# A change to a kernel

A Trainium2 kernel in Tile. Each change is traced through the code before it is run; then its result is given, and at the end why.

## The inputs

From the reference program:

~~~python
D_MODEL = 1024
BATCH = 1
SEQ = 2048
DEPTH = 1
DEC_BATCH = 1
DEC_SEQ = 32
PAST_LEN = 1024
CHUNK = 64
N_HEADS = 8
N_KV = 2
HEAD_DIM = 128
ATT_W = N_HEADS * HEAD_DIM
KV_W = N_KV * HEAD_DIM
ROT_FRAC = 4
ROPE_THETA = 500000.0
IDX_HEADS = 8
IDX_DIM = 64
TOPK_MAX = 256
CONV_W = 3
CONV_DIM = D_MODEL
Q_BLOCK = 128
EPS = 1e-6
SPLIT_SIZES = (ATT_W, KV_W, KV_W, ATT_W, IDX_HEADS * IDX_DIM, IDX_DIM, IDX_HEADS,
               CONV_DIM, CONV_DIM, CONV_DIM, CONV_DIM, D_MODEL, D_MODEL)
PROJ_W = 4 * ATT_W // 2 + 2 * KV_W + IDX_HEADS * IDX_DIM + IDX_DIM + IDX_HEADS + 4 * CONV_DIM + 2 * D_MODEL
kernel_name = "hybrid_streaming_dsa_shortconv_step"
_drawn_inputs = setup_inputs
def setup_inputs(seed: int = 0) -> dict:
    key = jax.random.key(seed)
    ks = jax.random.split(key, 20)
    f = jnp.float32
    nrm = lambda k, shape, s: jax.random.normal(k, shape, f) * s
    return {
        "x_prompt": nrm(ks[0], (BATCH, SEQ, D_MODEL), 1.0),
        "x_sample": nrm(ks[1], (DEC_BATCH, DEC_SEQ, D_MODEL), 1.0),
        "cache_k": nrm(ks[2], (DEC_BATCH, PAST_LEN, N_KV, HEAD_DIM), 1.0),
        "cache_v": nrm(ks[3], (DEC_BATCH, PAST_LEN, N_KV, HEAD_DIM), 1.0),
        "cache_idx_k": nrm(ks[4], (DEC_BATCH, PAST_LEN, IDX_DIM), 1.0),
        "state_conv": nrm(ks[5], (DEC_BATCH, CONV_W - 1, CONV_DIM), 1.0),
        "c_prompt": nrm(ks[6], (BATCH, D_MODEL), 1.0),
        "c_sample": nrm(ks[7], (DEC_BATCH, D_MODEL), 1.0),
        "w_ada": nrm(ks[8], (D_MODEL, 3 * D_MODEL), 0.5 * D_MODEL ** -0.5),
        "b_ada": nrm(ks[9], (3 * D_MODEL,), 0.01),
        "norm_g": 1.0 + nrm(ks[10], (D_MODEL,), 0.02),
        "w_in": nrm(ks[11], (D_MODEL, PROJ_W), D_MODEL ** -0.5),
        "q_norm_g": 1.0 + nrm(ks[12], (HEAD_DIM,), 0.02),
        "k_norm_g": 1.0 + nrm(ks[13], (HEAD_DIM,), 0.02),
        "conv_w": nrm(ks[14], (CONV_W, CONV_DIM), CONV_W ** -0.5),
        "w_pa": nrm(ks[15], (ATT_W, D_MODEL), ATT_W ** -0.5),
        "w_pb": nrm(ks[16], (CONV_DIM, D_MODEL), CONV_DIM ** -0.5),
        "w_out": nrm(ks[17], (D_MODEL, D_MODEL), D_MODEL ** -0.5),
    }
def setup_inputs(seed=0):
    import zlib
    import numpy as np
    out = dict(_drawn_inputs(seed))
    spreads = {}
    factors = {'cache_k': 7.457,
     'cache_v': 5.783,
     'cache_idx_k': 6.604,
     'state_conv': 2.8,
     'b_ada': 2.865,
     'q_norm_g': 8.0,
     'k_norm_g': 2.766}
    for name, (base, spread) in spreads.items():
        noise = np.random.default_rng([zlib.crc32(name.encode()), seed]).standard_normal(out[name].shape)
        drawn = base * np.exp(spread * noise) if base else spread * noise
        out[name] = __import__('jax').numpy.asarray(drawn.astype(out[name].dtype))
    for name, factor in factors.items():
        out[name] = (out[name] * factor).astype(out[name].dtype)
    return out
~~~

## The kernel

This version passes the check below. Parts that the changes do not touch are left out, as marked.

~~~python
import math
from contextlib import ExitStack
import numpy as np
import concourse.bass as bass
import concourse.tile as tile
from concourse import mybir
from concourse._compat import with_exitstack
F32 = mybir.dt.float32
F32R = mybir.dt.float32r
BF16 = mybir.dt.bfloat16
I32 = mybir.dt.int32
AF = mybir.ActivationFunctionType
# ... lines 13 to 16 left out
P = 128
D = 1024
KT = 8
# ... lines 20 to 27 left out
TB = 352
# ... lines 29 to 32 left out
TAKEN = -3.3e38
HUGE = 3.0e38
ROUNDS = 11
LATE = 4000
DVE_EVERY = 3
AHEAD = 3
EARLY = 300
FAST = 1.06
WAIT = 6.0
CQ, CK, CV, CZA, CQI, CKI, CWI = 0, 1024, 1280, 1536, 2560, 3072, 3136
CU, CBG, CCG, CZB, CGA, CGB = 3144, 4168, 5192, 6216, 7240, 8264
FCOL = (CCG, CU, CGA, CGB, CZB, CBG, CZA)
PAIRS = []
for _u in range(KT // 2):
    PAIRS += [("gg", _u, 2 * KT + _u), ("q", 2 * _u, 7 * KT + 2 * _u)]
for _ct in range(KT):
    _z = _ct // 2 % 2 + 4 * (_ct // 4)
    _mid = ("za", _z, 6 * KT + _z) if _ct % 2 else ("gg", KT // 2 + _ct // 2, 2 * KT + KT // 2 + _ct // 2)
# ... lines 51 to 58 stand in the diff
    for _c, _w in _cols:
        for _a in range(0, _w, P):
            TOFF[_c + _a] = _o
            _o += KT * min(P, _w - _a)
TCOLS = _o
SUMS_AT = (1, 4, 7, 10, 12, 15, 18, 20, 23, 26, 29, 32, 35)
class Env:
    def __init__(self, **kw):
        self.__dict__.update(kw)
def cuts(n, unit=P, most=4):
    k = n // unit
    parts = []
    m = -(-k // most)
    for i in range(m):
        parts.append((k // m + (1 if i < k % m else 0)) * unit)
    out, o = [], 0
    for w in parts:
        out.append((o, w))
        o += w
    return out
def weave(main, side, fast):
    tm = float(sum(c for c, _ in main)) or 1.0
    ts_ = float(sum(c for c, _ in side)) or 1.0
    done, j, acc = 0.0, 0, 0.0
    for c, f in main:
        f()
        done += c / tm
        while j < len(side) and (acc + 0.5 * side[j][0]) / ts_ <= done * fast:
            acc += side[j][0]
            side[j][1]()
            j += 1
    while j < len(side):
        side[j][1]()
        j += 1
@with_exitstack
def body(ctx, tc, x_prompt, x_sample, cache_k, cache_v, cache_idx_k, state_conv, c_prompt, c_sample,
# ... lines 95 to 97 left out
    V, S, G, T = nc.vector, nc.scalar, nc.gpsimd, nc.tensor
# ... lines 99 to 101 left out
    def nm(s):
        uid[0] += 1
        return f"{s}_{uid[0]}"
# ... lines 105 to 109 left out
    cp = ctx.enter_context(tc.tile_pool(name="cp", bufs=1))
# ... lines 111 to 146 left out
    wi = cp.tile([P, 17, 8], F32, name="wi")
# ... lines 148 to 162 left out
    def rsqrt_mean(dst, ss, n, width, tmp):
        V.tensor_scalar(tmp, ss, 1.0 / n, EPS, ALU.mult, ALU.add)
        G.tensor_tensor(dst, tmp, half[:tmp.shape[0], :width], ALU.pow)
    def split(hi, lo, src, eng=None):
        S.copy(hi, src)
        (eng or V).tensor_tensor(lo, src, hi.bitcast(F32), ALU.subtract)
    convw = vecs[:, 32:56].rearrange("p (j k) -> p j k", j=3)
    def idx_key(env, dst, off, src, n):
        d2 = env.small()
        G.tensor_copy(d2[:n, 0:64], src)
        G.tensor_copy(d2[:n, 64:128], src)
        def rest():
            pt = env.pst.tile([P, 512], F32, name=nm("pt"), tag="pt")
            T.transpose(pt[:, :n], d2[:n, :128], ident[:n, :n])
            hi = env.fp.tile([P, P], F32R, name=nm("kh"), tag="kh", bufs=1)
            S.copy(hi[:, :n], pt[:, :n])
            S.copy(dst[0:64, off:off + n], pt[0:64, :n])
            V.tensor_tensor(dst[64:128, off:off + n], pt[64:128, :n], hi[64:128, :n].bitcast(F32), ALU.subtract)
        return rest
    def index_steps(env, b, full):
# ... lines 183 to 189 left out
        steps = []
        def prep(g):
# ... lines 192 to 203 left out
            split(qh[:, :, :n], ql[:, :, :n], pt[:, :, :n])
            st["q", g] = qh, ql
        def head_weights():
# ... lines 207 to 209 left out
            for g in range(2):
                V.tensor_tensor(dw[:NS, P * g:P * g + P].rearrange("p (h q) -> p h q", h=4), ident[:NS, :NS].unsqueeze(1).to_broadcast([NS, 4, NS]),
                                wi[:NS, b, 4 * g:4 * g + 4].unsqueeze(2).to_broadcast([NS, 4, NS]), ALU.mult)
                T.transpose(pt[:, NS * g:NS * g + NS], dw[:NS, P * g:P * g + P], ident[:NS, :NS])
            V.tensor_copy(wt, pt[:, :2 * NS])
        def four(o, w):
# ... lines 216 to 218 left out
            for g in range(2):
                qh, ql = [x.rearrange("p h q -> p (h q)") for x in st["q", g]]
                pi = pst.tile([P, 512], F32, name=nm("pi"), tag="pt")
                T.matmul(pi[:, :w], qh, keys[:, o:o + w], start=True, stop=False)
                T.matmul(pi[:, :w], ql, keys[:, o:o + w], start=False, stop=True)
                r = small()
                S.activation(r[:, :w], pi[:, :w], AF.Relu)
                rs.append(r)
            st["r", o] = rs
        def summed(o, w):
            pi = psi.tile([P, 512], F32, name=nm("pi"), tag="pi")
            for g, r in enumerate(st.pop(("r", o))):
                T.matmul(pi[:NS, :w], st["w16"][:, NS * g:NS * g + NS], r[:, :w], start=(g == 0), stop=(g == 1))
            V.tensor_copy(st["sc"][:NS, o:o + w], pi[:NS, :w])
        def score(h, o, w):
# ... lines 234 to 238 left out
            pi = psi.tile([P, 512], F32, name=nm("pi"), tag="pi") if st["n"] % 3 == 0 else pst.tile([P, 512], F32, name=nm("pi"), tag="pt")
            T.matmul(pi[:n, :w], qh[:, h % 4, :n], keys[:, o:o + w], start=True, stop=False)
            T.matmul(pi[:n, :w], ql[:, h % 4, :n], keys[:, o:o + w], start=False, stop=True)
            S.activation(pi[:n, :w], pi[:n, :w], AF.Relu)
            if h == 0:
                V.tensor_scalar(sc[:n, o:o + w], pi[:n, :w], wi[:n, b, h:h + 1], None, ALU.mult)
            else:
                V.scalar_tensor_tensor(sc[:n, o:o + w], pi[:n, :w], wi[:n, b, h:h + 1], sc[:n, o:o + w], ALU.mult, ALU.add)
# ... lines 247 to 260 left out
        first = (0.7, lambda: prep(0))
# ... lines 262 to 273 left out
        if full:
            steps.insert(0, first)
# ... lines 276 to 285 left out
        def bracket():
# ... lines 287 to 290 left out
            S.activation(ga[:n, :l0], sc[:n, :l0], AF.Copy, accum_out=w[:n, 0:1])
            S.activation(ga[:n, :l0], sc[:n, :l0], AF.Square, accum_out=w[:n, 1:2])
            close()
            S.activation(ga[:n, :L], sc[:n, :L], AF.Sign, accum_out=w[:n, 56:57])
            S.activation(ga[:n, :L], ga[:n, :L], AF.Square, accum_out=w[:n, 57:58])
            G.tensor_scalar(w[:n, 2:4], w[:n, 0:2], 1.0 / l0, None, ALU.mult)
            G.tensor_tensor(w[:n, 4:5], w[:n, 2:3], w[:n, 2:3], ALU.mult)
            G.tensor_tensor(w[:n, 4:5], w[:n, 3:4], w[:n, 4:5], ALU.subtract)
            G.tensor_scalar(w[:n, 4:5], w[:n, 4:5], 0.0, None, ALU.max)
            G.tensor_tensor(w[:n, 5:6], w[:n, 4:5], rowc[:n, 1:2], ALU.pow)
# ... lines 301 to 304 left out
        def bisect(i):
            w = st["w"]
            t = w[:n, 6:7]
            if i % DVE_EVERY:
                S.activation(st["low"][:n, :L], st["sc"][:n, :L], AF.Sign, bias=t, scale=-1.0, accum_out=w[:n, 7:8])
# ... lines 310 to 314 left out
        def pick():
            w, sc, low = st["w"], st["sc"], st["low"]
            hi = w[:n, 9:10]
            V.tensor_tensor(hi, w[:n, 6:7], w[:n, 16 + ROUNDS:17 + ROUNDS], ALU.add)
            count(w[:n, 10:11], hi)
# ... lines 320 to 342 left out
            G.tensor_scalar(w[:n, 15:16], r, -4.0, None, ALU.add)
            G.tensor_tensor(w[:n, 15:16], w[:n, 15:16], w[:n, 15:16], ALU.mult)
            G.tensor_scalar(w[:n, 15:16], w[:n, 15:16], 16.5, None, ALU.is_gt)
            G.tensor_tensor(w[:n, 15:16], w[:n, 15:16], nz, ALU.mult)
            G.tensor_tensor(flag[:n], flag[:n], w[:n, 15:16], ALU.add)
# ... lines 348 to 353 left out
            S.activation(mb[:n, :L], low[:n, :L], AF.Copy, bias=NEG, scale=-NEG)
# ... lines 355 to 362 left out
        return first, steps, rest
    def differences(x, o, keep=lambda i: i):
        for d, p, q in ((o[0], x[0][1], x[0][0]), (o[1], x[1][1], x[0][1]), (o[2], x[1][1], o[0]), (o[3], x[1][0], o[2])):
            keep(G.tensor_tensor(d, p, q, ALU.subtract))
    def sample_pieces(src, dst, to, r0):
# ... lines 368 to 370 left out
        for k in range(2):
            G.tensor_copy(o[:, :, 2 * k:2 * k + 2, :], x[:, :, k, :, :])
# ... lines 373 to 375 left out
    def sample_steps(env):
        steps = []
        def group(g):
# ... lines 379 to 397 left out
            def logits(c):
# ... lines 399 to 405 left out
                S.copy(kt_[:, :n], pt[:, :n])
# ... lines 407 to 410 left out
            def softmax():
                w = st["w"]
                V.tensor_scalar(w[:, 3:4], w[:, 2:3], w[:, 6:7], -1.0, ALU.mult, ALU.mult)
                S.activation(st["s"], st["s"], AF.Exp, bias=w[:, 3:4], scale=w[:, 6:7], accum_out=w[:, 4:5])
                V.reciprocal(w[:, 5:6], w[:, 4:5])
                st["po"] = env.psi.tile([P, 512], F32, name=nm("po"), tag="pi")
            def weigh(c):
# ... lines 418 to 426 left out
                S.copy(p_[:m, :nj * P], pt[:m, :nj * P])
# ... lines 428 to 430 left out
            def close():
# ... lines 432 to 436 left out
                S.copy(a[:, 0:P], po[:, 0:P])
                V.tensor_tensor(a[:, 0:P], a[:, 0:P], po[:, P:2 * P], ALU.mult)
                store(a_s, a[:, 0:P].rearrange("p (h q) -> p h q", h=4))
            def gate():
# ... lines 441 to 443 left out
                G.tensor_tensor(z[:, 0:P], z[:, 0:P], z[:, P:2 * P], ALU.mult)
# ... lines 445 to 459 left out
    pst = pix.enter_context(tc.tile_pool(name="pst", bufs=2, space=PSUM))
    psi = pix.enter_context(tc.tile_pool(name="psi", bufs=1, space=PSUM))
# ... lines 462 to 470 left out
    def acc():
        return psm.tile([P, 512], F32, name=nm("pm"), tag="pm")
    with ExitStack() as p1:
        xp = p1.enter_context(tc.tile_pool(name="xp", bufs=1))
        wp = p1.enter_context(tc.tile_pool(name="wp", bufs=1))
# ... lines 476 to 482 left out
        def ada_load(i):
            src = w_ada[i].rearrange("p (k c) -> p k c", k=KT)
            k = ADA.index(i)
            if k == 7:
                ws = [xtile().rearrange("p (k c) -> p k c", k=4) for _ in range(2)]
# ... lines 488 to 507 left out
        def ada(i, pm, ws, hi, lo, pa):
            if hi is None:
                for kt in range(KT):
                    w = ws[0][:, kt, :] if len(ws) == 1 else ws[kt // 4][:, kt % 4, :]
                    T.matmul(pa[:4, :256], cs[:, kt, :].bitcast(F32), w, start=(kt == 0), stop=(kt == KT - 1))
            else:
                split(hi, lo, ws[0])
                for kt in range(KT):
                    T.matmul(pa[:4, :256], cs[:, kt, :], hi[:, kt, :], start=(kt == 0), stop=False)
                    T.matmul(pa[:4, :256], cs[:, kt, :], lo[:, kt, :], start=False, stop=(kt == KT - 1))
            row = ip.tile([P, 4, 2, 64], F32, name=nm("row"), tag="qd", bufs=2).rearrange("p a b c -> p (a b c)")
            V.tensor_copy(row[:4, :256], pa[:4, :256])
            for f in range(2):
                o = (i * 2 + f) * 4
                T.transpose(pm[:, o:o + 4], row[:4, f * P:(f + 1) * P], ident[:4, :4])
        def ada_bias(pm, f0, f1):
            pv_ = pm[:, 4 * f0:4 * f1].rearrange("p (f v) -> p f v", v=4)
            V.tensor_tensor(mod[:, f0:f1, :], pv_[:, :, 0:2], vecs[:, f0:f1].unsqueeze(2).to_broadcast([P, f1 - f0, 2]), ALU.add)
            V.tensor_tensor(mod[:, f0:f1, :], pv_[:, :, 2:4], mod[:, f0:f1, :], ALU.add)
# ... lines 527 to 533 stand in the diff
            V.tensor_copy(vecs, pt[:, :96])
            ct = small()[:, :16]
            S.activation(ct, vecs[:, 56:72], AF.Tanh, scale=0.5)
            V.scalar_tensor_tensor(ct, ct, 1.0, vecs[:, 56:72], ALU.add, ALU.mult)
            V.tensor_scalar(ct, ct, 0.5, None, ALU.mult)
            V.tensor_scalar(cg, ct.rearrange("p (v k) -> p v k", v=2), 0.25, None, ALU.mult)
            rows_of(cg.rearrange("p v k -> p (v k)"), small(), pt, 128, c_d)
            cv_ = ct.rearrange("p (v k) -> p k v", v=2)
            S.copy(cs[:, :, 0:2], cv_)
            V.tensor_tensor(cs[:, :, 2:4], cv_, cs[:, :, 0:2].bitcast(F32), ALU.subtract)
            pm = psi.tile([P, 512], F32, name=nm("pm"), tag="pi")
            for i in ADA:
                hl = (None, None)
                if 0 < ADA.index(i) < 6:
                    hl = [t[:, :, :256] for t in wtiles()]
                ada(i, pm, adaw[i], *hl, acc())
                if i > 3:
                    f = slice(2 * i - 8, 2 * i - 6)
                    ada_bias(pm, f.start, f.stop)
                    ada_bias(pm, 8 + f.start, 8 + f.stop)
# ... lines 554 to 570 left out
        def x_norm(j):
            if j in xraw:
                for (t, n, off), xt in zip(allp[j], xraw[j]):
                    sq = xp.tile([P, D], BF16, name=nm("sq"), tag="sq")
                    st = xp.tile([P, 4], F32, name=nm("st"), tag="st", bufs=4)
                    S.activation(sq[:n, :D], xt[:n, :D], AF.Square, accum_out=st[:n, 0:1])
# ... lines 577 to 579 left out
        def mk_h(j):
            pr, xs = allp[j], xnorm.pop(j)
            tot = sum(n for _, n, _ in pr)
# ... lines 583 to 585 left out
            for kt in range(KT):
                pt = pst.tile([P, 512], F32, name=nm("pt"), tag="pt") if kt % 3 < 2 or r0 == 0 else psi.tile([P, 512], F32, name=nm("pt"), tag="pi")
                for i, (t, n, _) in enumerate(pr):
# ... lines 589 to 593 left out
                split(hhi[:, kt, off:off + tot], hlo[:, kt, off:off + tot], f[:, :tot], eng=V if kt % 4 == 0 else G)
                if kt % 2:
                    store(h_d[kt - 1:kt + 1, :, r0:r0 + tot].rearrange("k p t -> p k t"), f2[:, :, :tot])
            x_load(j + 2)
            x_norm(j + 1)
        halved = {}
        def both(x, d, c0, tb):
            return x[:, :2 * tb].rearrange("p (h t) -> p h t", h=2), d.rearrange("p (h t) -> p h t", h=2)[:, :, c0:c0 + tb]
        def sums_load(ch, kt):
            t = ip.tile([P, SEQ], F32, name=nm("hv"), tag="sc", bufs=2)
            xs = halved[ch, kt] = t[:, 0:D], t[:, D:2 * D]
            for x, k in zip(xs, (kt, kt + 4)):
                tc.keep_in_program_order(load(*both(x, h_d[k], *CHUNKS[ch])))
        def block_sums(ch, kt):
            c0, tb = CHUNKS[ch]
            x1, x2 = halved.pop((ch, kt))
            a, b = slice(0, tb), slice(tb, 2 * tb)
            for o, p, q in ((x1[:, a], x1[:, b], x1[:, a]), (x1[:, b], x2[:, b], x1[:, b]),
                            (x2[:, b], x2[:, b], x1[:, a]), (x2[:, a], x2[:, a], x2[:, b])):
                tc.keep_in_program_order(V.tensor_tensor(o, p, q, ALU.subtract))
# ... lines 614 to 620 stand in the diff
                return
            r, o = [], 0
            for (c0, w) in wseq[i]:
                for a in range(0, w, P):
                    b_ = min(P, w - a)
                    rt = xp.tile([P, KT * P], F32, name=nm("wr"), tag="wr", bufs=3)[:, :KT * b_]
                    load(rt, w_t[:, TOFF[c0 + a]:TOFF[c0 + a] + KT * b_])
                    rt = rt.rearrange("p (k c) -> p k c", k=KT)
                    r.append((rt, o, b_))
                    o += b_
            wraw[i] = r
        def w_split(i):
            if i in wspl or i >= len(wseq):
# ... lines 634 to 643 stand in the diff
            hf = rot // 2
            base = 0 if rot == 32 else 32
            cosb = ropet[:n, t, base:base + hf].unsqueeze(1).unsqueeze(1).to_broadcast([n, h, 2, hf])
            sin = ropet[:n, t, base + hf:base + rot].unsqueeze(1).to_broadcast([n, h, hf])
            a = small()
            av = a[:n, 0:h * rot].rearrange("p (h d) -> p h d", h=h)
            bv = a[:n, 256:256 + h * rot].rearrange("p (h d) -> p h d", h=h)
            V.tensor_tensor(av.rearrange("p h (s d) -> p h s d", s=2), qn[:, :, 0:rot].rearrange("p h (s d) -> p h s d", s=2), cosb, ALU.mult)
            V.tensor_tensor(bv[:, :, 0:hf], qn[:, :, hf:rot], sin, ALU.mult)
            V.tensor_tensor(bv[:, :, hf:rot], qn[:, :, 0:hf], sin, ALU.mult)
            V.tensor_tensor(qn[:, :, 0:hf], av[:, :, 0:hf], bv[:, :, 0:hf], ALU.subtract)
            V.tensor_tensor(qn[:, :, hf:rot], av[:, :, hf:rot], bv[:, :, hf:rot], ALU.add)
        def norm_stage1(pm, n):
            sq = xp.tile([P, D], BF16, name=nm("sq"), tag="sq")
            st = xp.tile([P, 8], F32, name=nm("sn"), tag="sn", bufs=4)
            for h in range(2):
                S.activation(sq[:n, :P], pm[:n, h * P:(h + 1) * P], AF.Square, accum_out=st[:n, h:h + 1])
            rsqrt_mean(st[:n, 4:6], st[:n, 0:2], 128.0, 2, st[:n, 2:4])
            return st
        def norm_stage2(pm, sq, g, t, n):
            qn = small()
            for h in range(2):
                V.scalar_tensor_tensor(qn[:n, h * P:(h + 1) * P], pm[:n, h * P:(h + 1) * P], sq[:n, 4 + h:5 + h], g[:n], ALU.mult, ALU.mult)
# ... lines 667 to 672 stand in the diff
                now = pend[:]
                pend.clear()
# ... lines 675 to 681 stand in the diff
                r0 = t * P
                pm = acc()
                for kt in range(KT):
                    a, b_ = hhi[:, kt, off:off + n], hlo[:, kt, off:off + n]
                    T.matmul(pm[:n, :ncol], a, hi[:, kt, :ncol], start=(kt == 0), stop=False)
                    T.matmul(pm[:n, :ncol], a, lo[:, kt, :ncol], start=False, stop=False)
# ... lines 688 to 694 stand in the diff
                        qn = norm_stage2(pm, sq, gk, t, n)
                        dst = (k_p[0, r0:r0 + n] if t < NB else k_s[0]).rearrange("t h d -> t (h d)")
                        store(dst, qn[:n, :256])
                        store(k_d[r0:r0 + n, :], qn[:n, :256])
                    pend.append(fin)
                elif kind == "v":
                    vs = small()
                    S.copy(vs[:n, :256], pm[:n, :256])
                    S.dma_start((v_p[0, r0:r0 + n] if t < NB else v_s[0]).rearrange("t h d -> t (h d)"), vs[:n, :256])
# ... lines 704 to 719 stand in the diff
                        store(ki_d[r0:r0 + n, :], vs[:n, 256:320])
                        if t < NB:
                            pend.append(idx_key(env, kiT, r0, vs[:n, 256:320], n))
                        else:
                            pend.append(idx_key(env, kiS, PAST, vs[:n, 256:320], n))
                    pend.append(fin)
            def pair_ahead(i):
                if i + 2 < len(pairs):
                    mk_h(p0 + i + 2)
                if i == 1:
                    w_load(w0 + 2)
            for i, pr in enumerate(pairs):
                for pi in range(2):
                    for ti in range(2 * i, 2 * i + len(pr)):
                        steps.append((1.0, lambda pi=pi, ti=ti: chunk(pi, ti)))
                steps.append((0.3, lambda i=i: pair_ahead(i)))
            def third():
                w_split(w0 + 2)
                w_load(w0 + 3)
            steps.append((0.1, third))
            for pi in range(2, nw):
                for ti in range(len(tiles)):
                    steps.append((1.0, lambda pi=pi, ti=ti: chunk(pi, ti)))
            if first:
                for j in range(2):
                    at = len(steps) - (len(tiles) - 4 - 3 * j)
                    steps.insert(at, (0.3, lambda j=j: mk_h(p0 + len(pairs) + j)))
            else:
                at = {}
                for j in range(13):
                    at.setdefault(SUMS_AT[j], []).append(j)
                put = []
                for n, f in enumerate(steps):
                    put.append(f)
                    for j in at.get(n, ()):
                        if j < 12:
                            put.append((0.0, lambda c=divmod(j, 4): sums_load(*c)))
                        if j:
                            put.append((0.1, lambda c=divmod(j - 1, 4): block_sums(*c)))
                steps = put
            steps.append((0.1, flush))
            return steps
        def early_masks():
            for b in range(2):
                mb = ip.tile([P, SEQ], F32, name=nm("low"), tag="low").bitcast(BF16)
                V.memset(mb[:, :P * (b + 1)], 0.0)
                V.memset(mb[0:64, P * (b + 1) - 64:P * (b + 1)], NEG)
                store(m_d[b], mb[:, :P * (b + 1)])
        halves = []
        for hb in range(2):
            tiles = [(hb * 8 + i, P, i * P) for i in range(8)]
            if hb:
                tiles.append((NB, NS, 1024))
            halves.append((tiles, [tiles[i:i + 2] for i in range(0, len(tiles), 2)]))
        allp = halves[0][1] + halves[1][1]
        for hb, (tiles, pairs) in enumerate(halves):
            side = []
            if hb == 0:
                for i in ADA[1:5]:
                    adaw[i] = ada_load(i)
                x_load(0)
                x_norm(0)
                for i in ADA[5:7]:
                    adaw[i] = ada_load(i)
                w_load(0)
                adaw[ADA[7]] = ada_load(ADA[7])
                start()
                hhi = hp.tile([P, KT, 1056], F32R, name="hhi", tag="hhi")
                hlo = hp.tile([P, KT, 1056], F32R, name="hlo", tag="hlo")
                x_load(1)
                x_norm(1)
                mk_h(0)
                w_split(0)
                tables()
                w_load(1)
# ... lines 795 to 803 stand in the diff
                rest = {}
                for j in range(9):
                    if j < 8:
# ... lines 807 to 813 stand in the diff
        wx = p2.enter_context(tc.tile_pool(name="wx", bufs=1, reuse_waits="tile"))
        hps.append(p2.enter_context(tc.tile_pool(name="hpb", bufs=1, reuse_waits="tile")))
        pad(wx, "wx")
        pad(hps[1], "hpb")
        wraw, wsum, wop, bop = {}, {}, {}, {}
        def ev():
            return ep.tile([P, TB], F32, name=nm("ev"), tag="ev", bufs=7)
        PASSES = ((0, 1, 3), (4, 5), (2, 6))
        UNITS = [(ps, i) for ps in range(3) for i in range(NF)]
        def w_load(n):
            if n >= len(UNITS):
                return
            ps, i = UNITS[n]
            _, _, c = PAIRS[i]
            c1 = c + (1 if c >= 7 * KT else 2 if c >= 6 * KT else KT)
            if ps:
                r = wx.tile([P, 2, 512], F32, name=nm("wr"), tag="wr", bufs=2)
                if ps == 1:
                    load(r, w_f[c:c1 + 1:c1 - c, :, 512:1024].rearrange("a p c -> p a c"))
                else:
                    load(r, s_d[i].rearrange("p (a c) -> p a c", a=2))
                wraw[n] = dict(zip((("a2", "b2"), ("s1", "s4"))[ps - 1], (r[:, 0, :], r[:, 1, :])))
                return
            rs = []
            for cc in (c, c1):
                r = wx.tile([P, 2, 512], F32, name=nm("wr"), tag="wr", bufs=2)
                load(r, w_f[cc].rearrange("p (k c) -> p k c", k=2))
                rs += [r[:, 0, :], r[:, 1, :]]
            wraw[n] = dict(zip(("a1", "a2", "b1", "b2"), rs))
        def w_sums(n):
# ... lines 844 to 847 left out
            def total(key, x, y, op):
                st[key] = wx.tile([P, 512], F32, name=nm("ws"), tag="ws", bufs=4)
                G.tensor_tensor(st[key], x, y, op)
# ... lines 851 to 858 left out
        def w_piece(n, j):
# ... lines 860 to 864 left out
            hi = wx.tile([P, 512], F32R, name=nm("wo"), tag="wo", bufs=10)
            lo = wx.tile([P, 512], F32R, name=nm("wo"), tag="wo", bufs=10)
            split(hi, lo, src, eng=G)
            wop[n, k] = [t.rearrange("p (k c) -> p k c", k=4) for t in (hi, lo)]
        BTAG = {(0, 0): 0, (0, 1): 1, (0, 2): 2, (1, 0): 3, (1, 1): 4, (1, 2): 5, (3, 0): 6, (3, 1): 7, (3, 2): 8,
                (4, 0): 0, (4, 1): 1, (4, 2): 2, (5, 0): 3, (5, 1): 4, (5, 2): 5,
                (2, 0): 6, (2, 1): 0, (2, 2): 1, (6, 0): 2, (6, 1): 3, (6, 2): 4}
        def b_piece(k, ch):
            c0, tb = CHUNKS[ch]
            src, k0, hf = ((h_d, 0, 0), (t_d, 4, 1), (t_d, 0, 0), (t_d, 0, 1), (h_d, 4, 0), (t_d, 4, 0), (h_d, 4, 1))[k]
            tg = BTAG[k, ch]
            hi = hps[tg > 1].tile([P, 4, TB], F32R, name=nm("bh"), tag=f"bh{tg}")
            lo = hps[tg > 1].tile([P, 4, TB], F32R, name=nm("bl"), tag=f"bl{tg}")
            for kt in range(4):
                r = ev()
                load(r[:, :tb], src[k0 + kt, :, hf * HT + c0:hf * HT + c0 + tb])
                split(hi[:, kt, :tb], lo[:, kt, :tb], r[:, :tb])
            bop[k, ch] = (hi, lo)
        cvy = {}
        banks = {}
        def mm(n, k, ch, first):
            ps = acc() if first else banks.pop(ch)
            banks[ch] = ps
            tb = CHUNKS[ch][1]
            (wh, wl), (bh, bl) = wop[n, k], bop[k, ch]
            more = {} if first else {"skip_group_check": True}
            for kt in range(4):
                T.matmul(ps[:, :tb], wh[:, kt, :], bh[:, kt, :tb], start=(first and kt == 0), stop=False, **more)
                T.matmul(ps[:, :tb], wh[:, kt, :], bl[:, kt, :tb], start=False, stop=False, **more)
                T.matmul(ps[:, :tb], wl[:, kt, :], bh[:, kt, :tb], start=False, stop=(kt == 3), **more)
            return ps
        def keep(i, j, ch, ps):
# ... lines 897 to 900 left out
            else:
                S.copy(u[:, :tb], ps[:, :tb])
# ... lines 903 to 910 left out
        def fin(i, f, hf, ch, uu, ps, second):
            kind, ct, _ = PAIRS[i]
# ... lines 913 to 917 left out
            if kind == "q":
                query(ct, f, hf, ch, uu, ps, second)
                return
            if kind == "cu":
# ... lines 922 to 936 left out
                if last:
                    y = cvy["y"] = hps[1].tile([P, 4 * TB], F32, name=nm("y"), tag=("bl6", "bl5")[hf])
                    for (yo, co, n) in [(0, 0, npr)] + ([(npr, npr + 2, NS)] if hf else []):
                        S.mul(y[:, yo:yo + n], cv[:, co:co + n], convw[:, 0, ct:ct + 1])
# ... lines 941 to 950 left out
            if kind == "gg":
                S.activation(u[:, :tb], u[:, :tb], AF.Tanh, scale=0.5)
# ... lines 953 to 955 left out
            if kind == "za" or f == 0:
                th = wx.tile([P, 512], F32, name=nm("th"), tag="ws", bufs=4)
                S.activation(th[:, :tb], u[:, :tb], AF.Tanh, scale=0.5)
                V.scalar_tensor_tensor(u[:, :tb], th[:, :tb], 1.0, u[:, :tb], ALU.add, ALU.mult)
            if kind == "za":
# ... lines 961 to 973 left out
        def query(ct, f, hf, ch, uu, ps, second):
# ... lines 975 to 983 left out
            if ct == 0 and not second:
                S.activation(sg, u, AF.Square)
            else:
                S.activation(sq, u, AF.Square)
                V.tensor_tensor(sg, sg, sq, ALU.add)
            S.mul(u, u, vecs[:, 88 + ct + f:89 + ct + f])
            if ct == 0:
# ... lines 991 to 1000 left out
                G.tensor_tensor(x, a, sin, ALU.mult)
                G.tensor_tensor(y, b, sin, ALU.mult)
# ... lines 1003 to 1015 left out
        def factors(sg, t0):
# ... lines 1017 to 1021 left out
            G.tensor_tensor(ss[:104], ss[:104], half[:104, 0:1].to_broadcast([104, 80]), ALU.pow)
            store(r_d[t0:t0 + HT, :].rearrange("(j p) h -> p j h", p=104), ss[:104].rearrange("p (j h) -> p j h", h=8))
        def unit_steps(n):
# ... lines 1025 to 1027 left out
            def step(j, ch):
# ... lines 1029 to 1043 left out
                if j == 1 and ch == (1 if pss == 0 else 0):
                    w_load(n + 2)
# ... lines 1046 to 1058 left out
        w_load(0)
# ... lines 1060 to 1069 left out
        w_load(1)
# ... lines 1071 to 1073 left out
        for ps, blocks in enumerate(([16, 15, 14, 13, 12, 11, 10, 9, 8], [7, 6, 5], [4, 3, 2])):
            main, side = [], []
# ... lines 1076 to 1078 left out
            for k, (first, scores, rest) in enumerate(work):
                if k == 0:
                    side += [first, (WAIT, lambda: None)]
                side += scores
                if k + 1 < len(work):
                    rest.insert(ROUNDS // 2, work[k + 1][0])
                side += rest
            if ps == 2:
                side += sample
            weave(main, side, FAST)
# ... lines 1089 to 1097 left out
    def sum_steps(pool):
# ... lines 1099 to 1124 left out
        def unit(i):
            at = (i // 8, i // 4 % 2, i // 2 % 2)
            cols = slice(256 * (i % 2), 256 * (i % 2) + 256)
            st = {}
            def get():
                st["t"] = tile_()
                load(st["t"].rearrange("p (q c) -> p q c", q=4), w_q[at][:, :, cols])
            def add(o, p, q, op):
                w = st["t"].rearrange("p (q c) -> p q c", q=4)
                tc.keep_in_program_order(G.tensor_tensor(w[:, o, :], w[:, p, :], w[:, q, :], op))
            def put():
                store(o_d[at][:, :, cols], st["t"].rearrange("p (q c) -> p q c", q=4))
# ... lines 1137 to 1141 left out
        steps = [(0.0, units[0][0])]
        for i, (_, ops, put) in enumerate(units):
# ... lines 1144 to 1148 left out
    def attention(shared=None, aside=()):
        aside = list(aside)
        sums = []
        with ExitStack() as p2:
# ... lines 1153 to 1158 left out
            else:
                sp = p2.enter_context(tc.tile_pool(name="sp", bufs=2))
                pst = p2.enter_context(tc.tile_pool(name="pst2", bufs=3, space=PSUM))
# ... lines 1162 to 1185 left out
            def k_pair(j, kt_=None):
# ... lines 1187 to 1191 left out
                split(khi[:, :, j * P:(j + 2) * P], klo[:, :, j * P:(j + 2) * P], pt.rearrange("p (g s) -> p g s", g=2))
            def v_pair(j, vt=None):
                vt = pair_in(v_d, j, vt)
                split(vhi[:, j:j + 2, :], vlo[:, j:j + 2, :], vt.rearrange("p (j c) -> p j c", j=2))
# ... lines 1196 to 1198 left out
            turn = [0]
            def block(b):
# ... lines 1201 to 1206 left out
                def prep(qs=None):
                    mk = st["mk"] = mks.pop() if mks else (ke, kp)[turn[0] % 2].tile([P, SEQ], BF16, name=nm("mk"), tag=f"mk{turn[0] % 2}")
                    for g in range(2):
                        if g == 0:
                            load(mk[:, :L], m_d[b])
                            st["r"] = rts[:, turn[0] % 2, :]
# ... lines 1213 to 1218 left out
                        pool = (sp, aq)[turn[0] % 2]
                        qh = pool.tile([P, 4, P], F32R, name=nm("qh"), tag="qh", bufs=2)
                        ql = pool.tile([P, 4, P], F32R, name=nm("ql"), tag="ql", bufs=2)
                        split(qh, ql, q.rearrange("p (h q) -> p h q", h=4))
                        st["q", g] = (qh, ql)
                    turn[0] += 1
                def qk(pr):
# ... lines 1226 to 1232 left out
                    for i in range(2):
# ... lines 1234 to 1259 left out
                        S.activation(sm[:, :L], sm[:, :L], AF.Exp, bias=sc[:, 16 + i:17 + i], scale=r, accum_out=sc[:, 18 + i:19 + i])
                    V.reciprocal(sc[:, 20:22], sc[:, 18:20])
                    st[pr] = (sms, sc)
                def pv(pr):
                    sms, sc = st.pop(pr)
                    po = pso.tile([P, 512], F32, name=nm("po"), tag="pi")
                    g = pr // 2
                    rr = ap_.tile([P, 4], F32R, name=nm("rr"), tag="rr")
                    G.tensor_copy(rr[:, 0:2], sc[:, 20:22])
                    G.tensor_tensor(rr[:, 2:4], sc[:, 20:22], rr[:, 0:2].bitcast(F32), ALU.subtract)
                    dg = ap_.tile([P, 2, 256], F32R, name=nm("dg"), tag="dg")
                    for k in range(2):
                        G.tensor_tensor(dg[:, k, :].rearrange("p (i q) -> p i q", i=2), ident.unsqueeze(1).to_broadcast([P, 2, P]),
                                        rr[:, 2 * k:2 * k + 2].bitcast(F32).unsqueeze(2).to_broadcast([P, 2, P]), ALU.mult)
                    for j0 in range(0, nj, 2):
# ... lines 1275 to 1282 left out
                        split(th[:, :w], tl[:, :w], pt[:, :w])
# ... lines 1284 to 1298 left out
                    G.tensor_tensor(ps_[:, 4:6, :], ps_[:, 1:4:2, :], ps_[:, 0:2, :], ALU.subtract)
                    G.tensor_tensor(ps_[:, 6, :], ps_[:, 3, :], ps_[:, 4, :], ALU.subtract)
                    G.tensor_tensor(ps_[:, 7, :], ps_[:, 2, :], ps_[:, 6, :], ALU.subtract)
# ... lines 1302 to 1321 left out
            total = sum(c for c, _ in sums)
# ... lines 1323 to 1343 left out
            for _, f in sums:
                f()
    def outputs():
        with ExitStack() as p3:
            oa = p3.enter_context(tc.tile_pool(name="oa", bufs=1, reuse_waits="tile"))
            ob = p3.enter_context(tc.tile_pool(name="ob", bufs=1, reuse_waits="tile"))
            oc = p3.enter_context(tc.tile_pool(name="oc", bufs=1, reuse_waits="tile"))
            pss = [p3.enter_context(tc.tile_pool(name=f"ps3{i}", bufs=4, space=PSUM, reuse_waits="tile")) for i in range(2)]
            TQ = 384
            GROUPS = [(0, 384, 0), (768, 384, 0), (1536, 256, 16)]
# ... lines 1354 to 1356 left out
            STEPS = [(g, jb, j) for g in range(3) for jb in "bam" for j in range(7)]
# ... lines 1358 to 1360 left out
            wraw, wop, xop, quads, outs, gts, resid, turn = {}, {}, {}, {}, {}, {}, {}, [0, 0]
            def acc(i):
                return pss[i].tile([P, 512], F32, name=nm("ps"), tag="ps")
            def osplit(hi, lo, src, keep):
                S.copy(hi, src)
                ins = V.tensor_tensor(lo, src, hi.bitcast(F32), ALU.subtract)
# ... lines 1367 to 1372 left out
            def w_load(n):
                if n >= len(STEPS):
                    return
                g, jb, j = STEPS[n]
                summed, at = WSRC[KS[j] if j < 7 else 7]
                for i in range(2):
                    r = wraw[n, i] = oa.tile([P, 2, 512], F32, name=nm("rw"), tag="rw", bufs=4)
                    load(r, (o_d if summed else w_q)[MAT[jb], i, :, :, at, :].rearrange("h p c -> p h c"))
            def w_split(n):
                if n >= len(STEPS):
                    return
                wop[n] = []
                for i in range(2):
                    t = turn[0] % 4
                    turn[0] += 1
                    hi, lo = [(oa, oc)[t // 2].tile([P, 4, 256], F32R, name=nm(x), tag=f"{x}{t}") for x in ("wh", "wl")]
                    osplit(hi, lo, wraw.pop((n, i)).rearrange("p h (k c) -> p (h k) c", k=2), STEPS[n][1:] == ("m", 1))
                    wop[n].append((hi, lo))
# ... lines 1391 to 1421 left out
            def x_split(n):
# ... lines 1423 to 1427 left out
                t = turn[1] % 3
                turn[1] += 1
                pool = ob if t == 0 else oc
                pad(pool, (id(pool), t, 0))
                hi, lo = [pool.tile([P, 4, TQ], F32R, name=nm(x), tag=f"{x}{t}") for x in ("xh", "xl")]
                pad(pool, (id(pool), t, 1))
                osplit(hi[:, :, :tb], lo[:, :, :tb], src[:, :, :tb], (jb, j) == ("m", 1))
                xop[n] = hi, lo
# ... lines 1436 to 1438 left out
            def gate_load(u):
                if u < 2 * KT:
                    gws[u] = xtile(), xtile()
                    G.dma_start(gws[u][0], w_g[u // 2, :, 512 * (u % 2):512 * (u % 2) + 512])
# ... lines 1443 to 1464 left out
            def evict(g, jb, j, i, ps, w):
                if j < 3:
                    f, hf = ((0, 0), (0, 1), (1, 0))[j]
                    S.copy(out(g, jb, f, hf)[:, i, :w], ps[:, :w])
# ... lines 1469 to 1472 left out
            def by_gate(g, t, hf, i, dst, src):
                _, np_, ns = GROUPS[g]
# ... lines 1475 to 1478 left out
            def gated(g, jb, j):
# ... lines 1480 to 1482 left out
                if jb == "a":
# ... lines 1484 to 1488 left out
                    _, np_, ns = GROUPS[g]
                    if ns:
                        to = (slice(None), slice(4 * f, 4 * f + 4), slice(ns * hf, ns * hf + ns))
                        split(smh[to], sml[to], a[:, :, np_:tb])
            def bank(j, i, first):
                if first:
                    banks[BANK[j], i] = acc(BANK[j])
                return banks[BANK[j], i]
            def feature_step(n):
# ... lines 1498 to 1500 left out
                first = j in (0, 3, 4)
                more = {} if first else {"skip_group_check": True}
                for i in range(4):
                    ps = bank(j, i, first)
                    wh, wl = wop[n][i // 2]
                    wc = slice(i % 2 * P, i % 2 * P + P)
                    for kt in range(4):
                        T.matmul(ps[:, :tb], wh[:, kt, wc], xh[:, kt, :tb], start=(first and kt == 0), stop=False, **more)
                        T.matmul(ps[:, :tb], wh[:, kt, wc], xl[:, kt, :tb], start=False, stop=False, **more)
                        T.matmul(ps[:, :tb], wl[:, kt, wc], xh[:, kt, :tb], start=False, stop=(kt == 3), **more)
# ... lines 1511 to 1517 left out
            def sample_part(n, f, first, last):
                g, jb, j = STEPS[n]
                kh = {0: 0, 3: 1, 7: 0, 6: 1}[j]
                if first:
                    sbank[f] = acc(1 - f)
                ps = sbank[f]
                for i, (wh, wl) in enumerate(wop[n]):
                    c = slice(256 * i, 256 * i + 256)
                    for kt in range(4):
                        a, b = smh[:, 4 * kh + kt, :], sml[:, 4 * kh + kt, :]
                        T.matmul(ps[:NS, c], a, wh[:, kt, :], start=(first and kt == 0 and i == 0), stop=False, skip_group_check=True)
                        T.matmul(ps[:NS, c], a, wl[:, kt, :], start=False, stop=False, skip_group_check=True)
                        T.matmul(ps[:NS, c], b, wh[:, kt, :], start=False, stop=(kt == 3), skip_group_check=True)
# ... lines 1531 to 1538 left out
            def rows(n, i, q):
                g, _, j = STEPS[n]
# ... lines 1541 to 1543 left out
            def rows_load(n):
                g, jb, j = STEPS[n]
                if jb == "m" and 2 < j < 7:
                    resid[n] = [xtile() for _ in range(GROUPS[g][1] // P)]
# ... lines 1548 to 1550 left out
            def token_step(n):
# ... lines 1552 to 1560 left out
                first = j in (0, 3, 4)
# ... lines 1562 to 1564 left out
                for c in range(2):
                    wh, wl = wop[n][c]
                    cc = slice(256 * c, 256 * c + 256)
                    for i in range(nt):
                        ps = bank(j, i, first and c == 0)
                        tk = slice(i * P, i * P + P)
                        for kt in range(4):
                            T.matmul(ps[:, cc], xh[:, kt, tk], wh[:, kt, :], start=(first and kt == 0 and c == 0), stop=False, skip_group_check=True)
                            T.matmul(ps[:, cc], xh[:, kt, tk], wl[:, kt, :], start=False, stop=False, skip_group_check=True)
                            T.matmul(ps[:, cc], xl[:, kt, tk], wh[:, kt, :], start=False, stop=(kt == 3), skip_group_check=True)
# ... lines 1575 to 1577 left out
                        if j > 2:
# ... lines 1579 to 1581 left out
                            for q in range(2):
                                (G.dma_start if n + 1 < len(STEPS) else store)(y_p[0][rows(n, i, q)], o[64 * q:64 * q + 64])
                if ns and j in (0, 3):
                    sample_part(n, 0, j == 0, j == 3)
            w_load(0)
            x_load(0)
            w_split(0)
            x_split(0)
            for n in (1, 2):
                x_load(n)
                w_load(n)
# ... lines 1593 to 1597 left out
            for n, (g, jb, j) in enumerate(STEPS):
# ... lines 1599 to 1601 left out
                if not m0:
                    w_split(n + 1)
                    x_split(n + 1)
                if jb == "a" and j == 5:
                    w_split(n + 2)
                    x_split(n + 2)
                w_load(n + 3)
# ... lines 1609 to 1627 left out
    def general():
        with ExitStack() as pg:
            ip = pg.enter_context(tc.tile_pool(name="gip", bufs=1))
            psi = pg.enter_context(tc.tile_pool(name="gpsi", bufs=1, space=PSUM))
            pst = pg.enter_context(tc.tile_pool(name="gpst", bufs=3, space=PSUM))
# ... lines 1633 to 1646 left out
            for b in range(2, 17):
                for _, f in index_steps(env, b, True):
                    f()
            steps, gates = sample_steps(env)
            for f in [f for _, f in steps] + gates:
# ... lines 1652 to 1668 left out
def _consts():
    pos = np.concatenate([np.arange(SEQ), PAST + np.arange(NS)]).astype(np.float32)
    cols = []
    for rot in (32, 16):
# ... lines 1673 to 1675 left out
        cols += [np.cos(ang), np.sin(ang)]
    table = np.concatenate(cols, axis=1).astype(np.float32)
# ... lines 1678 to 1681 left out
    rots = np.stack([np.tile(t.T, (8, 1)) for t in cols[:2]]).astype(np.float32)
    heads = np.kron(np.eye(8), np.ones((16, 1)))
    return {"rope": table, "rots": rots, "ident": np.concatenate([np.eye(P), heads], axis=1).astype(np.float32), "rows": rows}
def _chunks(w):
    cols = np.concatenate([np.asarray(w)[:, c:c + D] for c in FCOL] + [np.asarray(w)[:, QCOL]], axis=1)
    return cols.reshape(KT, P, 8 * KT, P).transpose(2, 1, 0, 3).reshape(8 * KT, P, KT * P)
# ... lines 1688 to 1697 left out
def _pieces(w):
    w, parts = np.asarray(w).reshape(KT, P, -1).transpose(1, 0, 2), []
    for _, cols in TOK:
        for c, n in cols:
# ... lines 1702 to 1704 left out
def kernel(**inputs):
# ... lines 1706 to 1719 left out
    for name, a in src.items():
        a = np.ascontiguousarray(a)
        arrays[f"in_{name}_dram"] = a
        args.append(nc.dram_tensor(f"in_{name}_dram", a.shape, mybir.dt.from_np(a.dtype), kind="ExternalInput").ap())
    for i, shape in enumerate(_OUTS):
        args.append(nc.dram_tensor(f"out_{i}_dram", shape, F32, kind="ExternalOutput").ap())
# ... lines 1726 to 1729 left out
~~~

## The check

Each version is built for the chip and then run in the instruction-level simulator with its race detector on. The run must end, and the outputs must be finite and agree with the reference within bounds. A version can fail by a data race, a semaphore race, a deadlock, NaN or inf, wrong values, a read of memory that it has not written, or a refusal by the build. The simulator fills memory that was never written with NaN and refuses most reads of bytes that still belong to an earlier tile. Tile gives a tile its slot at its first write; tiles of one tag take their slots in the order in which the code first writes them, while other ready work may be reordered; a deadlock over slots is found when the kernel is built.

## Change 1, to the kernel above

~~~diff
--- before.py
+++ after.py
@@ -51,8 +51,8 @@
     PAIRS += [("cu", _ct, _ct), _mid, ("zb", _ct, 4 * KT + _ct)]
 PAIRS[-2:] = PAIRS[:-3:-1]
 NF = len(PAIRS)
-TOK = [("i0", [(CQI, 256), (CWI, 8)]), ("i1", [(CQI + 256, 320)]), ("k", [(CK, 256)])]
-TOK += [("v", [(CV, 256)])]
+TOK = [("k", [(CK, 256)]), ("v", [(CV, 256)]), ("i0", [(CQI, 256)]), ("i1", [(CQI + 256, 328)])]
+TWICE = 2
 QCOL = [CQ + 128 * _h + 16 * _t + _i for _t in range(KT) for _h in range(8) for _i in range(16)]
 TOFF, _o = {}, 0
 for _, _cols in TOK:
@@ -527,7 +527,7 @@
         turn = [0]
         def wtiles():
             turn[0] += 1
-            return [wp.tile([P, KT, 320], F32R, name=nm(tg), tag=f"{tg}{turn[0] % 2}") for tg in ("wh", "wl")]
+            return [wp.tile([P, KT, 336], F32R, name=nm(tg), tag=f"{tg}{turn[0] % 2}") for tg in ("wh", "wl")]
         def start():
             pt = pst.tile([P, 512], F32, name=nm("pt"), tag="pt")
             T.transpose(pt[:, :96], raw, ident[:96, :96])
@@ -614,7 +614,7 @@
             for x, k in ((x1, kt), (x2, kt + 4)):
                 store(*both(x, t_d[k], c0, tb)[::-1])
         nw = len(TOK)
-        wseq = [c for _, c in TOK] * 2
+        wseq = [c for _, c in TOK + TOK[:TWICE]]
         wraw, wspl = {}, {}
         def w_load(i):
             if i in wraw or i >= len(wseq):
@@ -634,10 +634,12 @@
                 return
             hi, lo = wtiles()
             for k, (rt, o, w) in enumerate(wraw.pop(i)):
-                split(hi[:, :, o:o + w], lo[:, :, o:o + w], rt, eng=G if i % nw < 2 and k == 1 else V)
+                split(hi[:, :, o:o + w], lo[:, :, o:o + w], rt, eng=G if i < nw and k == 1 else V)
             wspl[i] = (hi, lo)
-        def w_ahead(i):
+        def w_ahead(i, full):
             w_load(i + 1)
+            if full:
+                return
             w_split(i + 1)
             w_load(i + 2)
         def rope_apply(qn, h, rot, t, n):
@@ -667,6 +669,7 @@
             rope_apply(qn[:n, :256].rearrange("p (h d) -> p h d", h=2), 2, 32, t, n)
             return qn
         def tok_steps(tiles, pairs, w0, p0, first):
+            kinds = TOK if first else TOK[TWICE:] + TOK[:TWICE]
             pend = []
             steps = []
             def flush():
@@ -675,7 +678,7 @@
                 for f in now:
                     f()
             def chunk(pi, ti):
-                kind, cols = TOK[pi]
+                kind, cols = kinds[pi]
                 hi, lo = wspl[w0 + pi]
                 ncol = sum(w for _, w in cols)
                 t, n, off = tiles[ti]
@@ -688,7 +691,7 @@
                     T.matmul(pm[:n, :ncol], b_, hi[:, kt, :ncol], start=False, stop=(kt == KT - 1))
                 flush()
                 if ti == 1 and pi > 1:
-                    w_ahead(w0 + pi)
+                    w_ahead(w0 + pi, first and pi == nw - 1)
                 if kind == "k":
                     sq = norm_stage1(pm, n)
                     def fin():
@@ -704,16 +707,16 @@
                     S.dma_start(v_d[r0:r0 + n, :], vs[:n, :256])
                 elif kind == "i0":
                     vs = small()
-                    S.copy(vs[:n, :264], pm[:n, :264])
+                    S.copy(vs[:n, :256], pm[:n, :256])
                     def fin():
-                        V.tensor_copy(wi[:n, t, :], vs[:n, 256:264])
                         rope_apply(vs[:n, :256].rearrange("p (h d) -> p h d", h=4), 4, 16, t, n)
                         store(qi_d[r0:r0 + n, 0:256], vs[:n, :256])
                     pend.append(fin)
                 else:
                     vs = small()
-                    S.copy(vs[:n, :320], pm[:n, :320])
+                    S.copy(vs[:n, :328], pm[:n, :328])
                     def fin():
+                        V.tensor_copy(wi[:n, t, :], vs[:n, 320:328])
                         rope_apply(vs[:n, :320].rearrange("p (h d) -> p h d", h=5), 5, 16, t, n)
                         store(qi_d[r0:r0 + n, 256:512], vs[:n, :256])
                         store(ki_p[0, r0:r0 + n] if t < NB else ki_s[0], vs[:n, 256:320])
@@ -795,9 +798,6 @@
                 w_split(1)
                 mk_h(1)
             else:
-                w_split(nw)
-                w_load(nw + 1)
-                w_split(nw + 1)
                 side.append((1, early_masks))
                 ck = ip.tile([P, 8, 64], F32, name="ck", tag="qd", bufs=2)
                 load(ck, cache_idx_k[0].rearrange("(j p) d -> p j d", p=P))
@@ -807,7 +807,7 @@
                         side.append((0.3, lambda j=j: rest.update({j: idx_key(env, kiS, j * P, ck[:, j, :], P)})))
                     if j:
                         side.append((0.3, lambda j=j: rest.pop(j - 1)()))
-            weave(tok_steps(tiles, pairs, hb * nw, 4 * hb, hb == 0), side, FAST)
+            weave(tok_steps(tiles, pairs, hb * TWICE, 4 * hb, hb == 0), side, FAST)
     with ExitStack() as p2:
         ep = p2.enter_context(tc.tile_pool(name="ep", bufs=1, reuse_waits="tile"))
         hps = [p2.enter_context(tc.tile_pool(name="hpa", bufs=1, reuse_waits="tile"))]
~~~

### Trace

1. The diff, in order.
 - `TOK` becomes k, v, i0 (256 columns), i1 (328 columns, with `CWI` at its end); `TWICE = 2`.
 - `wtiles` grows from 320 to 336 columns (tags `wh0/1`, `wl0/1`).
 - `wseq` goes from 8 entries to 6: k, v, i0, i1, k, v.
 - `w_split` uses G for piece 1 when `i < nw`.
 - `w_ahead` takes `full` and returns after one load.
 - `tok_steps` picks `kinds`, rotated in the second half; `chunk` reads it, and the last `w_ahead` of the first half is full.
 - i0 copies 256 columns. i1 copies 328 and writes `wi` from `vs[:n, 320:328]`.
 - The second half loses `w_split(nw)`, `w_load(nw + 1)`, `w_split(nw + 1)`; its `w0` becomes 2.

2. Columns. CQI + 256 = 2816, and 2816 + 320 = 3136 = CWI, so a 328-wide range covers the index queries, the index key and the head weights. `TOFF` cuts it at 2816, 2944 and 3072, the last 72 wide. The total is 256 + 256 + 256 + 328 = 1096 columns, and the old total was 264 + 320 + 256 + 256 = 1096. The body of `_pieces` is partly left out, but it iterates `TOK`'s columns as `TOFF` does.

3. Shapes. `hi[:, :, o:o + w]` ends at 328, inside 336. `pm[:n, :328]` is 1312 bytes, within one 2 KiB bank. Each weight tile grows by 8 * 16 * 4 = 512 bytes, 2048 bytes over four tags; the pool total cannot be formed from the printed lines. `small()` is used up to column 512 elsewhere (`kt_[:, :n]`), so 328 fits. The G split reads SBUF pieces and writes SBUF, so it does not meet the rule in the Trainium skill's "GPSIMD Engine Reference" that this engine has no PSUM access.

4. Are the i0 and i1 weights still intact in the second half? ADA takes `wtiles` for indices 1 to 5, so turn = 5. `w_split(0)` takes turn 6 (tag 0), `w_split(1)` turn 7 (tag 1), `w_split(2)` in `third` turn 8 (tag 0), and `w_split(3)` in `w_ahead(2, False)` turn 9 (tag 1). At pi = 3, ti = 1 the call is `w_ahead(3, True)`: `w_load(4)` finds 4 in `wraw` and the function returns, so turn 10 is not taken over `wspl[2]`. The second half starts with w0 = 2: pi = 0 reads `wspl[2]` as i0 and pi = 1 reads `wspl[3]` as i1. The kinds match, and the removed splits are not needed.

5. Second half, later trips. `pair_ahead(1)` calls `w_load(4)`, already present. `third` runs `w_split(4)` (turn 10, tag 0) after every pi = 0 chunk, then `w_load(5)`. At pi = 2, ti = 1, `w_ahead(4, False)` splits 5 (turn 11, tag 1) after every pi = 1 chunk. pi = 3 reads `wspl[5]` as v. `w_split(6)` returns on `i >= len(wseq)`. Nothing is read before it is made.

6. Tag `wr` has three slots. Loads take 2, 2, 2, 3, 2, 2 pieces. The three-piece `w_load(3)` follows `w_split(2)` in code, and `w_load(4)` follows `w_split(3)`, so every slot's last reader is written before its next writer. No slot cycle appears in the printed lines.

7. Does the deferred work still finish? `chunk` issues its matmuls, calls `flush()`, then appends its `fin`. For i1, `fin` itself does `pend.append(idx_key(env, kiT, r0, vs[:n, 256:320], n))`: the call makes the two copies into `d2` and returns `rest`, which holds the transpose and both writes into `kiT`. So i1 needs two flushes after its chunk. `flush` takes `now = pend[:]`, clears `pend`, and runs `for f in now: f()` once; whatever those calls append stays in `pend` until another flush.

8. Earlier trips of i1 in the first half. Chunk ti = 0 appends fin0. Chunk 1 flushes fin0, which appends rest0, and then appends fin1. Chunk 2 flushes rest0 and fin1. A middle tile, ti = 4, has its fin in chunk 5 and its rest in chunk 6. These are complete.

9. Last trips. The kinds are k, v, i0, i1, so the final chunk is i1 with ti = 7. Its flush runs rest5 and fin6, leaving rest6, and then fin7 is appended. The two `mk_h` steps are inserted before the last chunks and never flush. Then comes the single `steps.append((0.1, flush))`: now = [rest6, fin7]. fin7 runs and appends rest7. No step follows.

10. Could the second half pick rest7 up? `pend = []` is made anew inside each `tok_steps` call, so the old list is dropped with rest7 in it. In the old order i1 was followed by the k and v chunks, whose flushes ran it. In the second half i1 is at pi = 1 and still has followers, so tiles 8 to 16, including the `kiS` one, are complete. Only t = 7 loses its index key.

11. What is missing: `S.copy(dst[0:64, off:off + n], ...)` and the `V.tensor_tensor` into `dst[64:128, off:off + n]` with off = 896 and n = 128. So `kiT[:, 896:1024]` has no writer on all 128 partitions. Its only printed prompt writer is this `idx_key` call; a prefill would have to lie in left-out lines, and even one would leave the scores wrong.

12. Who reads it? `four` and `score` run `T.matmul(pi[...], qh..., keys[:, o:o + w], ...)`. The binding of `keys` is left out, but blocks 16 down to 8 come first in the `ps` loop, and a prompt block from 8 on has keys 896 to 1023 in its past. The first such matmul takes unwritten SBUF as its moving operand. The cached sample block uses `kiS`, which is whole.

13. `wi` for t = 7 is written inside fin7, which does run, so head weights are complete. `ki_d`, `ki_p` and `qi_d` for t = 7 are also stored there.

14. Weighing: rotation, slots and columns hold. The dropped `rest` is certain on every schedule, since the instructions are never traced. Memory never written is read in the index scoring, and the NaN it holds would follow into scores and thresholds. The forecast is a read of unwritten memory, with NaN as the neighbouring way to report the same fault.

Verdict before the run: it reads memory that it has not written, or goes out of bounds (chance of passing: 3 in 100).

### Result

The version read memory that it had not written, or went out of bounds.

~~~text
RuntimeError: Attempt to read data for sbuf tensor kiT_140 (id: 24) accessed memory that's partially uninitialized
~~~

## Trying a fix

Steps 9 to 11 found it: the error's `kiT_140` is the index-key tile, whose columns 896 to 1023 lose rest7. A repair must run the nested callback before the index scoring; a second trailing `flush` does so and keeps the new order.

~~~diff
--- before.py
+++ after.py
@@ -761,5 +761,5 @@
                             put.append((0.1, lambda c=divmod(j - 1, 4): block_sums(*c)))
                 steps = put
-            steps.append((0.1, flush))
+            steps += [(0.1, flush), (0.0, flush)]
             return steps
         def early_masks():
~~~

The first trailing flush runs rest6 and fin7, and the second runs rest7, which writes all 128 partitions of `kiT` at the missing columns. In the second half the list is already empty. The zero cost leaves the weave unchanged, and no new tag or tile size appears. Weight turns and columns were traced as sound, so the remaining risk is a fault in left-out lines that the early stop hid. Chance of passing: 91 in 100.

The patched version passed the check.

The run confirms that the second trailing `flush` cures the fault: the dropped closure now runs, and the check passes. It gives up no part of the change and adds no wait beyond what the restored writes need. In the second half `v` comes last and appends nothing, so both closing flushes find an empty list there. Change 1 is the version with the first list entry alone, and it failed. The patched version was not run on a chip. No other printed place needs the same mend.

## Why change 1 failed

The deciding rule comes from the code: a closure appended while `flush` runs is not part of `now`, so it needs a later flush. Before the change the `k` and `v` chunks followed `i1`, and their flushes ran its last closure. On a chip (not run) the key columns would hold whatever SBUF held, giving wrong index scores for the prompt, so the harm is real.

The trace in hindsight. The forecast was right. Step 9 decided it, by counting flushes after the last `i1` chunk; steps 7 and 10 carry the reasons. The recounts hold: 1096 columns before and after, a last piece of 72, `wtiles` turns 6 to 11, off = 896. Steps 11 and 12 rested partly on left-out lines, the possible prefill of `kiT` and the binding of `keys`; the message settles that part of `kiT` was unwritten and read. Step 2 relied on the unseen body of `_pieces`; the patched version keeps the new columns and passes. Step 14's NaN was a consequence that the checker's refusal came before.

To carry over. When a change reorders the kinds of work that share a deferred queue, count for the kind that now comes last how many flushes its chain of closures needs, and compare with the flushes that still follow.
